# A change to a kernel

A Trainium2 kernel in Tile. Each change is traced through the code before it is run; then its result is given, and at the end why.

## The inputs

From the reference program:

~~~python
D_MODEL = 1024
BATCH = 1
SEQ = 256
DEPTH = 2
EXPAND = 2
WIDTH = EXPAND * D_MODEL
HEAD_DIM = 128
A_HEADS = WIDTH // HEAD_DIM
B_HEADS = WIDTH // HEAD_DIM
N_A = DEPTH // 2
N_B = DEPTH - N_A
CHUNK = 64
Q_BLOCK = 128
EPS = 1e-6
HEAD_DIM_2 = 64
A_HEADS_2 = 8
A_KV_HEADS = 2
A_WIDTH = A_HEADS_2 * HEAD_DIM_2
A_KV_WIDTH = A_KV_HEADS * HEAD_DIM_2
IDX_HEADS = 4
IDX_DIM = 64
IDX_SCALE = (IDX_HEADS * IDX_DIM) ** -0.5
TOPK_MAX = 256
POOL_WINDOWS = (2, 4, 8, 16)
POOL_GROUP = 128
POOL_WIDTH = POOL_GROUP * len(POOL_WINDOWS)
EVEN_MIX_WIDTH = A_WIDTH + POOL_WIDTH
EVEN_IN_COLS = A_WIDTH + 2 * A_KV_WIDTH + IDX_HEADS * IDX_DIM + IDX_DIM + IDX_HEADS + POOL_WIDTH
C_HEADS = 16
C_WIDTH = C_HEADS * HEAD_DIM_2
D_FF = -(-8 * D_MODEL // (3 * 256)) * 256
N_EVEN = (DEPTH + 1) // 2
N_ODD = DEPTH // 2
_drawn_inputs = setup_inputs
def setup_inputs(seed=0):
    out = dict(first_inputs(seed))
    for name, value in second_inputs(seed + 1).items():
        if name != "x":
            out[name + "_2"] = value
    return out
def setup_inputs(seed=0):
    import zlib
    import numpy as np
    out = dict(_drawn_inputs(seed))
    spreads = {}
    factors = {'norm_g': 4.352,
     'a_onorm_g': 6.526,
     'kv_mod_b': 7.15,
     'kv_norm_g': 8.0,
     'kv_fb': 3.01,
     'k_norm_g': 8.0,
     'b_q_norm_g': 8.0,
     'ev_q_norm_g_2': 5.831,
     'ev_k_norm_g_2': 8.0,
     'norm_ffn_g_2': 5.614,
     'ev_pool_scale_2': 5.528}
    for name, (base, spread) in spreads.items():
        noise = np.random.default_rng([zlib.crc32(name.encode()), seed]).standard_normal(out[name].shape)
        drawn = base * np.exp(spread * noise) if base else spread * noise
        out[name] = __import__('jax').numpy.asarray(drawn.astype(out[name].dtype))
    for name, factor in factors.items():
        out[name] = (out[name] * factor).astype(out[name].dtype)
    return out
~~~

## The kernel

This version passes the check below. Parts that the changes do not touch are left out, as marked.

~~~python
from collections import deque
import numpy as np
import concourse.bacc as bacc
import concourse.bass as bass
import concourse.tile as tile
from concourse import mybir
from concourse._compat import with_exitstack
from concourse.bass_utils import run_bass_kernel_spmd
F32 = mybir.dt.float32
F32R = mybir.dt.float32r
U32 = mybir.dt.uint32
AF = mybir.ActivationFunctionType
# ... lines 13 to 15 left out
T, D, W = 256, 1024, 2048
KD = D // 128
# ... lines 18 to 21 left out
EPS = 1e-6
# ... lines 23 to 28 left out
for _n, _w in (
    ("scale0", 8), ("shift0", 8), ("gate0", 8), ("scalekv", 8), ("shiftkv", 8),
    ("scale1", 8), ("shift1", 8), ("gate1", 8),
    ("g0", 8), ("gkv", 8), ("g1", 8), ("lb0", 16), ("lb1", 16), ("onorm", 16),
    ("kg", 1), ("qg", 1), ("mix0", 8), ("mix1", 8), ("ffn0", 8), ("ffn1", 8),
    ("evq", 1), ("evk", 1), ("pscale", 4), ("fb", 1),
):
    VEC[_n] = (sum(w for _, w in VEC.values()), _w)
NVEC = sum(w for _, w in VEC.values())
NADA = 64
# ... lines 39 to 45 stand in the diff
    spl_p = ctx.enter_context(tc.tile_pool(name="spl", bufs=3))
    big = ctx.enter_context(tc.tile_pool(name="big", bufs=1))
    tmp = ctx.enter_context(tc.tile_pool(name="tmp", bufs=1))
# ... lines 49 to 54 stand in the diff
            nc.sync.dma_start(out=t, in_=ap)
    def mark(label):
        mark.next = label
    mark.next = None
    def t2(tag, shape=(128, 512), bufs=None):
        room = {"D": 768, "Q": 544, "X": 768, "Z": 1280}.get(tag, 512)
        t = tmp.tile([128, room], F32, tag=tag, name=tag, bufs=bufs)[:, :int(np.prod(shape[1:]))]
        return t if len(shape) == 2 else t.rearrange("p (a b) -> p a b", a=shape[1])
    def ps(tag, bufs, shape=(128, 512)):
        return psum.tile(list(shape), F32, tag=tag, name="ps_" + tag, bufs=bufs)
    def gps():
        return ps("g", 4)
    def mm(o, l, r, start, stop_):
        i = pe.matmul(o, l, r, start=start, stop=stop_, skip_group_check=True)
        if mark.next:
            MARKS.append((i.ins.name, mark.next))
            mark.next = None
    def mm3(o, wh, wl, ah, al, first, last, weights_move=False):
        for n, (w, v) in enumerate(((wh, ah), (wh, al), (wl, ah))):
            l, r = (v, w) if weights_move else (w, v)
            mm(o, l, r, first and n == 0, last and n == 2)
    def f(x):
        return x.bitcast(F32)
    side = deque()
    def tick():
        for g in list(side):
            try:
                next(g)
            except StopIteration:
                side.remove(g)
# ... lines 85 to 87 left out
    class Stream:
# ... lines 89 to 92 left out
        def add(self, ap, n, ada=None):
            self.items.append((ap, n, ada))
# ... lines 95 to 99 left out
        def load(self, upto):
            while self.loaded <= min(upto, len(self.items) - 1):
                i = self.loaded
                ap, n, _ = self.items[i]
# ... lines 104 to 107 left out
        def do_split(self):
            i = self.split
            _, n, ada = self.items[i]
# ... lines 111 to 116 left out
            else:
# ... lines 118 to 120 left out
                dve.tensor_tensor(l[:, :n], t[:, :n], f(h)[:, :n], ALU.subtract)
# ... lines 122 to 131 left out
    ws = Stream()
    act.preload_act_table_set("natural_log_exp_and_others")
    vec = const.tile([128, NVEC], F32, name="vec")
    nc.sync.dma_start(out=vec, in_=a["vec"])
    xs = const.tile([128, KD, T], F32, name="xs")
    silu_c = tmp.tile([128, 1280], F32, tag="Z", name="silu_c", bufs=1)[:, 0:D]
    nc.scalar.dma_start(out=silu_c, in_=a["c"].to_broadcast([128, D]))
# ... lines 139 to 144 stand in the diff
    ada_acc = const.tile([128, NADA], F32, name="ada_acc")
    k_ada = 0
    for k in range(KD):
# ... lines 148 to 163 stand in the diff
    ws.add(a["wkw"], 544)
    for j in range(1, 6):
        ws.add(a["wev"][j], 2048)
    for j in range(4):
        ws.add(a["wevo"][j], 2048)
    for l in range(2):
# ... lines 170 to 173 left out
                ws.add(a["wodo"][j], 2048)
        for j in range(22):
            ws.add(a["wf"][l, j], 2048)
        for j in range(16):
# ... lines 178 to 183 stand in the diff
    pool.memset(seg, 1.0)
    pool.memset(seg.rearrange("p (c s) -> p c s", s=CHUNK)[:, :, 0:1], 0.0)
    ws.load(1)
    def silu_of(dst, z, e):
        act.activation(e, z, AF.Exp, scale=-1.0)
        act.activation(e, e, AF.Ln, bias=1.0)
        act.activation(e, e, AF.Exp, scale=-1.0)
        dve.tensor_tensor(dst, z, e, ALU.mult)
    ctmp = [t2("A"), t2("B")]
# ... lines 193 to 195 left out
    def rstd_ps(p, r, d, n=512, lnscale=None):
        act.activation(r, p, AF.Ln, bias=eps, scale=1.0 / d)
        if lnscale is None:
            act.activation(r, r, AF.Exp, scale=-0.5)
        else:
            act.activation(r, r, AF.Exp, scale=-0.5, bias=lnscale)
    lb = const.tile([128, NH], F32, name="lb")
    oml = const.tile([128, NH], F32, name="oml")
    lnk = const.tile([128, NH], F32, name="lnk")
    lt = const.tile([128, 3, NH], F32, name="lt")
    dve.tensor_tensor(lt[:, 2], V("lb0", 0, 16), V("lb1", 0, 16), ALU.max)
    dve.tensor_tensor(lt[:, 0], V("lb0", 0, 16), lt[:, 2], ALU.subtract)
    dve.tensor_tensor(lt[:, 1], V("lb1", 0, 16), lt[:, 2], ALU.subtract)
    act.activation(lt[:, 0:2], lt[:, 0:2], AF.Exp)
    dve.tensor_tensor(lt[:, 2], lt[:, 0], lt[:, 1], ALU.add)
    dve.reciprocal(lt[:, 2], lt[:, 2])
# ... lines 212 to 226 stand in the diff
        return h, l
    class Norm:
        def __init__(self, gain=None):
            self.gain = gain
            self.ssq = small.tile([128, T], F32, tag="ssq", name="ssq")
            self.n = 0
            if gain:
                self.h, self.l = new_a()
        def add(self, n):
            v = xs[:, n]
            if self.gain:
                g = V(self.gain, n)
                act.activation(self.h[:, n], v, AF.Identity, scale=g)
                dve.scalar_tensor_tensor(self.l[:, n], v, g, f(self.h)[:, n], ALU.mult, ALU.subtract)
            if self.n == 0:
                act.activation(self.ssq, v, AF.Square)
# ... lines 243 to 259 stand in the diff
        else:
            dve.scalar_tensor_tensor(xs[:, n], acc, gate[:, n:n + 1], xs[:, n], ALU.mult, ALU.add)
    def ada_cols(name, base, n, step):
        t = const.tile([128, n], F32, name="ada_" + name)
        dve.tensor_tensor(t, ada_acc[:, base:base + step * n].rearrange("p (k s) -> p k s", s=step)[:, :, 0], V(name, 0, n), ALU.add)
        return t
    def stream_f(h, l, p, act_h, act_l, ncols=256, k0=0, nk=KD):
        hv = h[:, :nk * ncols].rearrange("p (k n) -> p k n", n=ncols)
        lv = l[:, :nk * ncols].rearrange("p (k n) -> p k n", n=ncols)
        for k in range(nk):
            for n in range(0, ncols, 128):
                m = min(128, ncols - n)
                mm3(p[:m, 2 * n:2 * n + T], hv[:, k, n:n + m], lv[:, k, n:n + m], act_h[:, k], act_l[:, k], k == 0 and n == 0, k == nk - 1)
    def stream_t(h, l, p, act_h, act_l, c0=0, cw=256, ncols=256):
        hv = h[:, :KD * ncols].rearrange("p (k n) -> p k n", n=ncols)
        lv = l[:, :KD * ncols].rearrange("p (k n) -> p k n", n=ncols)
        for k in range(KD):
            for t in range(2):
                s = slice(128 * t, 128 * t + 128)
                mm3(p[:, cw * t:cw * (t + 1)], hv[:, k, c0:c0 + cw], lv[:, k, c0:c0 + cw], act_h[:, k, s], act_l[:, k, s], k == 0 and t == 0, k == KD - 1, weights_move=True)
    def out_proj(nk, oh, ol, done):
# ... lines 281 to 284 left out
        for c in range(nch - tail):
            h, l = ws.take()
            for kk in range(2):
                k = 2 * c + kk
                for n in range(KD):
                    s = slice(1024 * kk + 128 * n, 1024 * kk + 128 * n + 128)
                    mm3(acc[n], h[:, s], l[:, s], oh(k), ol(k), k == 0 and n % 2 == 0, False)
            tick()
        drain()
        last = [ws.take(c) for c in range(tail)]
        for n in (0, 2, 4, 6, 1, 3, 5, 7):
            for c in range(tail):
                for kk in range(2):
                    k = 2 * (nch - tail + c) + kk
                    h, l = last[c]
                    s = slice(1024 * kk + 128 * n, 1024 * kk + 128 * n + 128)
                    mm3(acc[n], h[:, s], l[:, s], oh(k), ol(k), False, k == nk - 1)
            done(n, acc[n])
    def finish_now():
        for n in range(KD):
            nc.sync.dma_start(out=out[:, n], in_=xs[:, n])
    p = ps("m", 1)
# ... lines 307 to 314 stand in the diff
    def modulated(k, r, scl, shf, h, l):
        t = small.tile([128, T], F32, tag="sq", name="hk")
        dve.scalar_tensor_tensor(t, xs[:, k], scl[:, k:k + 1], r, ALU.mult, ALU.mult)
        act.activation(t, t, AF.Identity, bias=shf[:, k:k + 1])
        act.activation(h[:, k], t, AF.Copy)
        dve.tensor_tensor(l[:, k], t, f(h)[:, k], ALU.subtract)
    att_ps = [ps("s", 2), ps("s", 2)]
    att_sb = const.tile([128, 2, 2, 384], F32, name="att_sb")
    pool.memset(att_sb, 0.0)
    for t in att_ps:
        dve.memset(t[64:128, 0:64], 0.0)
# ... lines 326 to 348 stand in the diff
        dve.tensor_tensor(c4(B), c4(A), bl.to_broadcast([128, 8, CHUNK]), ALU.subtract)
        st.update(A=A, B=B, C=Cc, D=Dd)
        return st
    def hgrn_head_b(j, st, pq):
        A, B, Cc, Dd = st["A"], st["B"], st["C"], st["D"]
        act.activation(Cc, Dd, AF.Exp)
        Q, X = t2("Q"), t2("X", (128, 2, 384))
        dve.tensor_tensor(Q, pq, Cc, ALU.mult)
        for h in range(2):
            s = slice(T * h, T * h + T)
            b = lnk[:, 2 * j + h:2 * j + h + 1]
            act.activation(A[:, s], A[:, s], AF.Exp, scale=-1.0, bias=b)
            act.activation(B[:, s], B[:, s], AF.Exp, scale=-1.0, bias=b)
        Qv = Q.rearrange("p (h c s) -> p h c s", h=2, s=CHUNK)
        dl = Cc.rearrange("p (h c s) -> p h c s", h=2, s=CHUNK)[:, :, :, CHUNK - 1:CHUNK]
# ... lines 364 to 368 left out
        st.update(Q=Q, X=X)
    def hgrn_rest(j, st, pv):
        A, B, Q, X = st["A"], st["B"], st["Q"], st["X"]
# ... lines 372 to 398 left out
    def head_norm(j, st, po):
        sq = t2("E")
        act.activation(sq, po, AF.Square)
        yield
        pm = ps("m", 1)
        mm(pm, ones, sq, True, True)
        rr = t2("F")
        rstd_ps(pm, rr, 128.0)
        on = t2("E")
        dve.tensor_tensor(on, po, rr, ALU.mult)
        dve.tensor_tensor(on, on, st["G"], ALU.mult)
        yield
        split_o(oh, ol, 2 * j, on)
    def split_o(h, l, k, v):
        act.copy(h[:, k:k + 2].rearrange("p k t -> p (k t)"), v)
        dve.tensor_tensor(l[:, k:k + 2].rearrange("p k t -> p (k t)"), v, f(h)[:, k:k + 2].rearrange("p k t -> p (k t)"), ALU.subtract)
    def gate_of(j, pg, gain):
        e, g = t2("C"), t2("G", bufs=2)
        act.activation(e, pg, AF.Exp, scale=-1.0)
        act.activation(e, e, AF.Ln, bias=1.0)
        act.activation(e, e, AF.Exp, scale=-1.0)
        if gain:
            for h in range(2):
                s = slice(T * h, T * h + T)
                dve.scalar_tensor_tensor(g[:, s], pg[:, s], V("onorm", 2 * j + h), e[:, s], ALU.mult, ALU.mult)
        else:
            dve.tensor_tensor(g, pg, e, ALU.mult)
# ... lines 426 to 432 stand in the diff
        h, l = ws.take()
        dve.scalar_tensor_tensor(scl0[:, k:k + 1], ada_acc[:, 2 * k:2 * k + 1], 1.0, V("scale0", k), ALU.add, ALU.add)
        dve.tensor_tensor(scl0[:, k:k + 1], scl0[:, k:k + 1], V("g0", k), ALU.mult)
        dve.tensor_tensor(shf0[:, k:k + 1], ada_acc[:, 2 * k + 1:2 * k + 2], V("shift0", k), ALU.add)
        modulated(k, r, scl0, shf0, hh, hl)
        for i, p in enumerate((pfz, pq, pv, pg)):
            for n in range(2):
                if i == 2:
                    s = slice(128 * n, 128 * n + 128)
                    mm3(p[:, 256 * n:256 * n + 256], h[:, 512:768], l[:, 512:768], hh[:, k, s], hl[:, k, s], k == 0 and n == 0, k == KD - 1, weights_move=True)
                else:
                    c = slice(256 * i + 128 * n, 256 * i + 128 * n + 128)
                    mm3(p[:, 256 * n:256 * n + 256], h[:, c], l[:, c], hh[:, k], hl[:, k], k == 0 and n == 0, k == KD - 1)
# ... lines 446 to 449 left out
    st = hgrn_head_a(0, pfz)
# ... lines 451 to 460 left out
    for j in range(1, 8):
        p = gps()
        h, l = ws.take()
        stream_f(h, l, p, hh, hl)
        st = hgrn_head_a(j, p)
        tick()
        p = gps()
        h, l = ws.take()
        stream_f(h, l, p, hh, hl)
        hgrn_head_b(j, st, p)
        tick()
        p = gps()
        h, l = ws.take()
        stream_t(h, l, p, hh, hl)
        rest = hgrn_rest(j, st, p)
        tick()
        p = gps()
        h, l = ws.take()
        stream_f(h, l, p, hh, hl)
        side.append(rest)
        tick()
        st["G"] = gate_of(j, p, True)
    mark("hgrn_out")
    gate0 = ada_cols("gate0", 16, 8, 1)
    shkv = ada_cols("shiftkv", 25, 8, 2)
    sckv = ada_cols("scalekv", 24, 8, 2)
    dve.tensor_scalar(sckv, sckv, 1.0, None, ALU.add)
    dve.tensor_tensor(sckv, sckv, V("gkv", 0, 8), ALU.mult)
    sh1 = ada_cols("shift1", 41, 8, 2)
# ... lines 490 to 496 stand in the diff
        nrm.add(n)
    out_proj(NH, lambda k: oh[:, k], lambda k: ol[:, k], done0)
    dump("oh", f(oh))
    dump("ol", f(ol))
# ... lines 501 to 507 stand in the diff
        modulated(k, r, sckv, shkv, kvh, kvl)
    for k in range(KD):
        modulated(k, r, sc1, sh1, hh, hl)
    wh, wl = ws.take()
    pf = ps("m", 1)
    for k in range(KD):
        s = slice(16 * k, 16 * k + 16)
        mm3(pf[:16, :T], wh[:, s], wl[:, s], kvh[:, k], kvl[:, k], k == 0, k == KD - 1)
    F = t2("F")[:16, 0:T]
    fe = t2("E")[:16].rearrange("p (a t) -> p a t", a=2)
    act.activation(fe[:, 0], pf[:16, :T], AF.Identity, bias=V("fb")[:16])
    act.activation(fe[:, 1], fe[:, 0], AF.Abs)
    act.activation(fe[:, 1], fe[:, 1], AF.Exp, scale=-1.0)
# ... lines 521 to 540 stand in the diff
        dve.tensor_reduce(mx[:, :, 1], sc[:, :, 128:384], AX.X, ALU.max, negate=True)
        for h in range(nheads):
# ... lines 543 to 562 stand in the diff
            pS = ps("s", 2)
# ... lines 564 to 574 stand in the diff
            pt = ps("s", 2)
            transposed(sc, h, pt)
            pts.append(pt)
        pT = att_sb[:, j % 2]
        for h in range(2):
            act.copy(pT[:, h], pts[h][:, 0:384])
        yield
        po = ps("o", 1)
        for h in range(2):
            s = slice(T * h, T * h + T)
            vh = slice(128 * h, 128 * h + 128)
            mm(po[:, s], v[:, 0, vh], pT[:, h, 0:256], True, False)
            mm(po[:, T * h + 128:T * h + T], v[:, 1, vh], pT[:, h, 256:384], False, True)
        on = t2("E")
        dve.tensor_tensor(on, po, st["G"], ALU.mult)
# ... lines 590 to 618 stand in the diff
            for b in range(2):
                pe.transpose(pt[:, 16 * b:16 * b + 16], F[:, 128 * b:128 * b + 128], C("ident")[:16, :16])
            dve.tensor_copy(Ft.rearrange("p b h -> p (b h)"), pt[:, 0:32])
        tick()
        h, l = ws.take()
        p = gps()
        stream_f(h, l, p, hh, hl)
        side.append(fox_queries(j, st, p))
        tick()
        h, l = ws.take()
        p = gps()
        stream_t(h, l, p, kvh, kvl)
        st["v"] = t2("Vv", (128, 2, 256), bufs=2)
        act.copy(st["v"], p.rearrange("p (t c) -> p t c", t=2))
        tick()
# ... lines 634 to 642 stand in the diff
        nrm.add(n)
    out_proj(NH, lambda k: oh[:, k], lambda k: ol[:, k], done1)
    if stop == "l1":
        return finish_now()
    def head_out(k, po):
        act.copy(oh[:, k], po[:, 0:T])
        dve.tensor_tensor(ol[:, k], po[:, 0:T], f(oh)[:, k], ALU.subtract)
    def pv64(po, v, vc, pT, h):
        ro = slice(64 * h, 64 * h + 64)
        mm(po[ro, 0:T], v[:, 0, vc:vc + 64], pT[:, h, 0:256], True, False)
        mm(po[ro, 128:T], v[:, 1, vc:vc + 64], pT[:, h, 256:384], False, True)
    def bc2(x):
        return x[:, None, :].to_broadcast([x.shape[0], 2, T])
    def h2(x):
        return x.rearrange("p (h t) -> p h t", h=2)
    mark("even")
    ah, al = nrm.h, nrm.l
    kz = t2("Z", (128, 1280))[:, 0:1024].rearrange("p (g h t) -> p g h t", g=2, h=2)
    pool.memset(kz[64:128, :, 0], 0.0)
    pool.memset(kz[0:64, :, 1], 0.0)
    poolw = t2("D")
    nc.scalar.dma_start(out=poolw, in_=a["poolw"])
    oh = big.tile([128, NH, T], F32R, name="oh")
    ol = big.tile([128, NH, T], F32R, name="ol")
# ... lines 667 to 676 stand in the diff
    ki = t2("Q", (128, 2, T))
    pool.memset(ki[64:128, 0], 0.0)
    pool.memset(ki[0:64, 1], 0.0)
    wi = small.tile([128, 2, 4], F32, tag="wi", name="wi")
# ... lines 681 to 695 stand in the diff
            pS = ps("s", 2)
            q0 = T * (h // 2)
# ... lines 698 to 704 stand in the diff
                else:
                    dve.scalar_tensor_tensor(score[:, s], work[:, s], w, score[:, s], ALU.mult, ALU.add)
        dve.tensor_tensor(work, score, C("MB"), ALU.add)
        m8 = small.tile([128, 8], F32, tag="m8", name="m8")
        w1, w0 = work[:, 128:384], work[64:128, 0:128]
        for i in range(8):
            dve.max(m8, w1)
            dve.match_replace(w1, m8, w1, TAKEN)
            if i == 3:
                yield
        yield
# ... lines 716 to 718 left out
        yield
        dve.tensor_scalar(sb[:, 128:384], w1, -2.0e38, FAR, ALU.is_gt, ALU.mult)
        pool.memset(sb[0:64, 0:128], 0.0)
        dve.tensor_scalar(sb[64:128, 0:128], w0, -2.0e38, FAR, ALU.is_gt, ALU.mult)
        dve.tensor_tensor(sb, sb, C("MB"), ALU.add)
    sel = select()
# ... lines 725 to 765 stand in the diff
        q = qn[j // 2][:, T * (j % 2):T * (j % 2) + T]
        sc = t2("X", (128, 2, 384))
        for h in range(2):
# ... lines 769 to 776 stand in the diff
        for h in range(2):
            pt = ps("s", 2)
            transposed(sc, h, pt)
            act.copy(pT[:, h], pt[:, 0:384])
        yield
        po = ps("o", 1)
# ... lines 783 to 785 left out
    def dsa_all():
        while sel in side:
            yield
        for j in range(4):
            yield from dsa(j)
    side.append(dsa_all())
    def pooled(i, u):
        pl = t2("B")
# ... lines 794 to 801 left out
            dve.tensor_tensor(c[:, 16:32], e, C("rc")[:, 16 * g:16 * g + 16], ALU.mult)
# ... lines 803 to 805 left out
        for n in range(2):
            g = 2 * i + n
            pm = ps("m", 1)
# ... lines 809 to 814 left out
    for j in range(2):
# ... lines 816 to 821 left out
        tick()
    mark("even_out")
    tick()
    nrm = Norm("ffn0")
    def done_plain(n, acc):
        residual(n, acc)
        nrm.add(n)
# ... lines 829 to 831 left out
    def ffn(nrm, layer):
        ah, al = nrm.h, nrm.l
        oh = big.tile([128, NH, T], F32R, name="oh")
        ol = big.tile([128, NH, T], F32R, name="ol")
        xh, xl = new_a()
        r = None
        def part(j):
            if 2 * j < NH:
# ... lines 840 to 854 stand in the diff
            dve.tensor_tensor(pl, h2(m), f(ph), ALU.subtract)
        for j in range(11):
            h, l = ws.take()
# ... lines 858 to 864 stand in the diff
            stream_f(h, l, p3, ah, al)
            side.append(half(j, p1, p3))
            tick()
        tick()
        for n in range(KD):
            p = gps()
            for i in range(2):
                h, l = ws.take()
                for kk in range(11):
                    k = 11 * i + kk
                    s = slice(128 * kk, 128 * kk + 128)
                    ph, pl = part(k // 2)
                    mm3(p[:, 0:T], h[:, s], l[:, s], ph[:, k % 2], pl[:, k % 2], k == 0, k == KF - 1)
                drain()
            yield n, p[:, 0:T]
    mark("ffn0")
    nxt = Norm("mix1")
    for n, acc in ffn(nrm, 0):
        residual(n, acc)
        nxt.add(n)
    nrm = nxt
# ... lines 886 to 891 stand in the diff
    pool.memset(kz[0:64, :, 1], 0.0)
    oh = big.tile([128, NH, T], F32R, name="oh")
    ol = big.tile([128, NH, T], F32R, name="ol")
    def rev(x):
        return bass.AP(tensor=x.tensor, offset=x.offset + 383, ap=[x.ap[0], [-1, 384]])
    def stick(g, i, q, v):
        X = t2("X", (128, 2, 384))
        Y = t2("D", (128, 2, 384))
        pS = [ps("s", 2) for _ in range(2)]
        for h in range(2):
            mm(pS[h][:, 0:128], q[:, T * i:T * i + 128], kz[:, i, h, 0:128], True, True)
            mm(pS[h][:, 128:384], q[:, T * i + 128:T * i + 256], kz[:, i, h], True, True)
        for h in range(2):
            act.activation(X[:, h], pS[h][:, 0:384], AF.Abs)
        act.activation(X, X, AF.Exp, scale=-1.0)
        act.activation(X, X, AF.Ln, bias=1.0)
        for h in range(2):
            dve.scalar_tensor_tensor(X[:, h], pS[h][:, 0:384], 0.0, X[:, h], ALU.max, ALU.add)
        for h in range(2):
            dve.tensor_tensor_scan(rev(Y[:, h]), rev(C("SM")), rev(X[:, h]), 0.0, ALU.mult, ALU.add)
            dve.tensor_tensor(Y[:, h], pS[h][:, 0:384], Y[:, h], ALU.subtract)
        act.activation(Y, Y, AF.Exp)
        yield
        pT = att_sb[:, i]
        for h in range(2):
            pt = ps("s", 2)
            transposed(Y, h, pt)
            dve.tensor_tensor(pT[:, h], pt[:, 0:384], C("MT"), ALU.mult)
        yield
        po = ps("o", 1)
        for h in range(2):
            pv64(po, v, 128 * i + 64 * h, pT, h)
        head_out(2 * g + i, po)
    for g in range(4):
        h, l = ws.take()
# ... lines 927 to 934 stand in the diff
        h, l = ws.take()
        p = gps()
        stream_f(h, l, p, ah, al)
        for rows, hf in ((lo, 0), (hi, 1)):
            dve.tensor_tensor(kz[rows, :, hf], h2(p)[rows], bc2(r[rows]), ALU.mult)
        tick()
        h, l = ws.take()
        p = gps()
        stream_t(h, l, p, ah, al)
        v = t2("Vv", (128, 2, 256), bufs=2)
        for b in range(2):
            act.activation(v[:, b], p[:, T * b:T * b + T], AF.Identity, scale=rt[:, b:b + 1])
        side.append(stick(g, 0, q, v))
        tick()
        side.append(stick(g, 1, q, v))
    mark("odd_out")
    nrm = Norm("ffn1")
# ... lines 952 to 958 left out
def _constants():
# ... lines 960 to 964 left out
    ident = np.eye(128)
    blk = (p // 64 == np.arange(128)[None, :] // 64) * 1.0
# ... lines 967 to 970 left out
    sm = (key <= query - 2) * 1.0
    mt = (tk < tq) * 1.0
    pos = np.arange(1, 17)
    rc = np.concatenate([1.0 / np.minimum(pos, w) for w in (2, 4, 8, 16)])[None, :] + np.zeros((128, 1))
    return np.ascontiguousarray(np.concatenate([ident, blk, mb, mi, sm, mt, rc], axis=1).astype(np.float32))
def _layout(i):
    A = {}
# ... lines 978 to 984 left out
    parts = dict(
        shift0=cols(mb[0][:D]), scale0=cols(mb[0][D:2 * D]), gate0=cols(mb[0][2 * D:]),
        shiftkv=cols(kvb[:D]), scalekv=cols(kvb[D:]),
        shift1=cols(mb[1][:D]), scale1=cols(mb[1][D:2 * D]), gate1=cols(mb[1][2 * D:]),
        g0=cols(ng[0]), gkv=cols(i["kv_norm_g"]), g1=cols(ng[1]),
        lb0=cols(i["a_lb_logits"][0]), lb1=cols(i["a_lb_logits"][1]), onorm=cols(i["a_onorm_g"][0]),
        kg=cols(i["k_norm_g"]), qg=cols(i["b_q_norm_g"][0]),
        mix0=cols(i["norm_mix_g_2"][0]), mix1=cols(i["norm_mix_g_2"][1]),
        ffn0=cols(i["norm_ffn_g_2"][0]), ffn1=cols(i["norm_ffn_g_2"][1]),
        evq=cols(np.tile(i["ev_q_norm_g_2"][0], 2)), evk=cols(np.tile(i["ev_k_norm_g_2"][0], 2)),
# ... lines 995 to 1013 left out
    def rows(w):
# ... lines 1015 to 1048 left out
~~~

## The check

Each version is built for the chip and then run in the instruction-level simulator with its race detector on. The run must end, and the outputs must be finite and agree with the reference within bounds. A version can fail by a data race, a semaphore race, a deadlock, NaN or inf, wrong values, a read of memory that it has not written, or a refusal by the build. The simulator fills memory that was never written with NaN and refuses most reads of bytes that still belong to an earlier tile. Tile gives a tile its slot at its first write; tiles of one tag take their slots in the order in which the code first writes them, while other ready work may be reordered; a deadlock over slots is found when the kernel is built.

## Change 1, to the kernel above

~~~diff
--- before.py
+++ after.py
@@ -39,7 +39,6 @@
 @with_exitstack
 def hybrid_kernel(ctx, tc, a, out, stop=None):
     nc = tc.nc
-    ctx.enter_context(tc.manual_schedule())
     pe, dve, act, pool = nc.tensor, nc.vector, nc.scalar, nc.gpsimd
     const = ctx.enter_context(tc.tile_pool(name="const", bufs=1))
     raw_p = ctx.enter_context(tc.tile_pool(name="raw", bufs=4))
@@ -49,6 +48,7 @@
     small = ctx.enter_context(tc.tile_pool(name="small", bufs=2))
     dram = ctx.enter_context(tc.tile_pool(name="dram", bufs=1, space=bass.MemoryType.DRAM))
     psum = ctx.enter_context(tc.tile_pool(name="ps", bufs=1, space=PSUM))
+    BLK = ((0, slice(0, 128), 128), (1, slice(128, 384), 256))
     def dump(name, ap):
         if DBG:
             t = nc.dram_tensor("dbg_" + name, ap.shape, F32, kind="ExternalOutput").ap()
@@ -139,6 +139,7 @@
     nc.sync.dma_start(out=xs, in_=a["x"])
     CW = a["cst"].shape[1]
     cst = const.tile([128, CW], F32, name="cst")
+    nc.scalar.dma_start(out=cst, in_=a["cst"])
     def V(name, i=0, n=1):
         o, w = VEC[name]
         return vec[:, o + i:o + i + n]
@@ -148,16 +149,23 @@
         ws.add(a["ada"][k], 2048, ada=2 * k)
         ws.add(a["wa0"][k], 1024)
     k_ada = 8
+    def add_ada():
+        nonlocal k_ada
+        ws.add(a["ada"][k_ada], 2048, ada=2 * k_ada)
+        k_ada += 1
     for j in range(28):
         ws.add(a["wa"][j], 2048)
-        if j >= 2 and k_ada < 32:
-            ws.add(a["ada"][k_ada], 2048, ada=2 * k_ada)
-            k_ada += 1
+        if j >= 2 and j % 2 == 0 and k_ada < 21:
+            add_ada()
     for j in range(8):
         ws.add(a["wao"][j], 2048)
+        if k_ada < 28:
+            add_ada()
     ws.add(a["wfl"], 128)
     for j in range(32):
         ws.add(a["wb"][j], 2048)
+        if j >= 8 and k_ada < 32:
+            add_ada()
     for j in range(8):
         ws.add(a["wbo"][j], 2048)
     ws.add(a["wev"][0], 2048)
@@ -178,6 +186,8 @@
             ws.add(a["wf2"][l, j], 1408)
     ones = const.tile([128, 128], F32, name="ones")
     eps = const.tile([128, 1], F32, name="eps")
+    mhalf = const.tile([128, 16], F32, name="mhalf")
+    pool.memset(mhalf, -0.5)
     seg = const.tile([128, 512], F32, name="seg")
     pool.memset(ones, 1.0)
     pool.memset(eps, EPS)
@@ -212,15 +222,27 @@
     dve.tensor_tensor(lb, lt[:, 0], lt[:, 2], ALU.mult)
     dve.tensor_scalar(oml, lb, -1.0, 1.0, ALU.mult, ALU.add)
     act.activation(lnk, oml, AF.Ln)
-    def sumsq_ps(src):
+    def C(name):
+        o = {"ident": 0, "blk": 128, "MB": 256, "MI": 640, "SM": 1024, "MT": 1408, "rc": 1792}[name]
+        w = {"ident": 128, "blk": 128, "MB": 384, "MI": 384, "SM": 384, "MT": 384, "rc": 64}[name]
+        return cst[:, o:o + w]
+    def rsqrt_small(m, n):
+        pool.tensor_tensor(m, m, mhalf[:, :n], ALU.pow)
+    def stream_r(p, both=True):
+        rt = small.tile([128, 2], F32, tag="rt", name="rt")
+        dve.tensor_scalar(rt, p[:, 0:2], 1.0 / D, EPS, ALU.mult, ALU.add)
+        rsqrt_small(rt, 2)
+        dg = small.tile([128, T], F32, tag="sq", name="dg")
+        for b in range(2):
+            dve.tensor_scalar(dg[:, 128 * b:128 * b + 128], C("ident"), rt[:, b:b + 1], None, ALU.mult)
         p = ps("m", 1)
-        for k, s in enumerate(src):
-            mm(p[:, :T], ones, s, k == 0, k == len(src) - 1)
-        return p
-    def new_r(p):
+        mm(p[:, :T], ones, dg, True, True)
         r = small.tile([128, T], F32, tag="r", name="r")
-        rstd_ps(p[:, :T], r, float(D))
-        return r
+        dve.tensor_copy(r, p[:, :T])
+        return r, rt
+    def token_sums(p, src, first, last):
+        for b in range(2):
+            mm(p[:, b:b + 1], src[:, 128 * b:128 * b + 128], ones[:, 0:1], first and b == 0, last)
     def new_a():
         h = big.tile([128, KD, T], F32R, tag="ah", name="ah", bufs=2)
         l = big.tile([128, KD, T], F32R, tag="al", name="al", bufs=2)
@@ -243,17 +265,15 @@
             else:
                 q = small.tile([128, T], F32, tag="sq", name="sq")
                 act.activation(q, v, AF.Square)
-                dve.tensor_tensor(self.ssq, self.ssq, q, ALU.add)
+                if self.n < KD - 1:
+                    dve.tensor_tensor(self.ssq, self.ssq, q, ALU.add)
+                self.last = q
             self.n += 1
         def r(self):
-            return new_r(sumsq_ps([self.ssq]))
-        def r_tok(self):
             p = ps("m", 1)
-            for i in range(2):
-                mm(p[:, i:i + 1], self.ssq[:, 128 * i:128 * i + 128], ones[:, 0:1], True, True)
-            r = small.tile([128, 2], F32, tag="rt", name="rt")
-            rstd_ps(p[:, 0:2], r, float(D))
-            return r
+            token_sums(p, self.ssq, True, False)
+            token_sums(p, self.last, False, True)
+            return stream_r(p)
     def residual(n, acc, gate=None):
         if gate is None:
             dve.tensor_tensor(xs[:, n], acc, xs[:, n], ALU.add)
@@ -307,8 +327,8 @@
     for k in range(KD):
         q = small.tile([128, T], F32, tag="sq", name="sq")
         act.activation(q, xs[:, k], AF.Square)
-        mm(p[:, :T], ones, q, k == 0, k == KD - 1)
-    r = new_r(p)
+        token_sums(p, q, k == 0, k == KD - 1)
+    r, _ = stream_r(p)
     hh, hl = new_a()
     scl0 = const.tile([128, KD], F32, name="scl0")
     shf0 = const.tile([128, KD], F32, name="shf0")
@@ -326,23 +346,20 @@
         dve.memset(t[64:128, 256:320], 0.0)
     oh = big.tile([128, NH, T], F32R, name="oh")
     ol = big.tile([128, NH, T], F32R, name="ol")
-    def C(name):
-        o = {"ident": 0, "blk": 128, "MB": 256, "MI": 640, "SM": 1024, "MT": 1408, "rc": 1792}[name]
-        w = {"ident": 128, "blk": 128, "MB": 384, "MI": 384, "SM": 384, "MT": 384, "rc": 64}[name]
-        return cst[:, o:o + w]
     def c4(x):
         return x.rearrange("p (c s) -> p c s", s=CHUNK)
     def hgrn_head_a(j, pfz):
         st = {}
         A, B, Cc, Dd = t2("A"), t2("B"), t2("C"), t2("D")
-        dve.tensor_scalar(A, pfz, -80.0, None, ALU.max)
-        act.activation(B, A, AF.Exp, scale=-1.0)
+        act.activation(B, pfz, AF.Abs)
+        act.activation(B, B, AF.Exp, scale=-1.0)
         act.activation(B, B, AF.Ln, bias=1.0)
-        act.activation(Cc, B, AF.Exp, scale=-1.0)
+        dve.scalar_tensor_tensor(A, pfz, 0.0, B, ALU.max, ALU.add)
+        dve.scalar_tensor_tensor(B, pfz, 0.0, B, ALU.min, ALU.subtract)
+        act.activation(Cc, B, AF.Exp)
         for h in range(2):
             s = slice(T * h, T * h + T)
             act.activation(Cc[:, s], Cc[:, s], AF.Ln, scale=oml[:, 2 * j + h:2 * j + h + 1], bias=lb[:, 2 * j + h:2 * j + h + 1])
-        dve.tensor_tensor(A, A, B, ALU.add)
         dve.tensor_tensor_scan(Dd, seg, Cc, 0.0, ALU.mult, ALU.add)
         dve.tensor_tensor(A, A, Dd, ALU.add)
         bl = c4(Dd)[:, :, CHUNK - 1:CHUNK]
@@ -426,7 +443,6 @@
         return g
     mark("hgrn")
     ws.ensure(3)
-    nc.scalar.dma_start(out=cst[:, :CW], in_=a["cst"])
     pfz, pq, pv, pg = gps(), gps(), gps(), gps()
     dump("r", r)
     for k in range(KD):
@@ -490,7 +506,6 @@
     sc1 = ada_cols("scale1", 40, 8, 2)
     dve.tensor_scalar(sc1, sc1, 1.0, None, ALU.add)
     dve.tensor_tensor(sc1, sc1, V("g1", 0, 8), ALU.mult)
-    gate1 = ada_cols("gate1", 56, 8, 1)
     nrm = Norm()
     def done0(n, acc):
         residual(n, acc, gate0)
@@ -501,7 +516,7 @@
     if stop == "l0":
         return finish_now()
     mark("fox")
-    r = nrm.r()
+    r, _ = nrm.r()
     kvh, kvl = new_a()
     hh, hl = new_a()
     for k in range(KD):
@@ -521,20 +536,14 @@
     act.activation(fe[:, 1], fe[:, 1], AF.Ln, bias=1.0)
     dve.scalar_tensor_tensor(fe[:, 1], fe[:, 0], 0.0, fe[:, 1], ALU.min, ALU.subtract)
     one16 = ones[:16, 0:1].to_broadcast([16, T])
+    dve.tensor_scalar(fe[:, 1], fe[:, 1], -1.0, None, ALU.mult)
     dve.tensor_tensor_scan(F, one16, fe[:, 1], 0.0, ALU.mult, ALU.add)
     Fd = dram.tile([16, T], F32, name="Fd")
     nc.scalar.dma_start(out=Fd, in_=F)
     Ft = const.tile([128, 2, 16], F32, name="Ft")
-    kscale = float(128.0 ** -0.5)
-    lnks = const.tile([128, 1], F32, name="lnks")
-    pool.memset(lnks, float(np.log(kscale)))
-    def fox_norm(p, sq, gain, dst, lnscale=None):
-        pm = ps("m", 1)
-        mm(pm, ones, sq, True, True)
-        rr = t2("F")
-        rstd_ps(pm, rr, 128.0, lnscale=lnscale)
-        dve.scalar_tensor_tensor(dst, p, V(gain), rr, ALU.mult, ALU.mult)
-    def softmax(sc, heads, bias_of, nheads=2):
+    qkg = const.tile([128, 1], F32, name="qkg")
+    dve.tensor_tensor(qkg, V("qg"), V("kg"), ALU.mult)
+    def softmax(sc, nheads=2):
         mx = small.tile([128, nheads, 2], F32, tag="mx", name="mx")
         sm = small.tile([128, nheads, 2], F32, tag="sm", name="sm")
         dve.tensor_reduce(mx[:, :, 0], sc[:, :, 0:128], AX.X, ALU.max, negate=True)
@@ -543,20 +552,20 @@
             for b, s in ((0, slice(0, 128)), (1, slice(128, 384))):
                 act.activation(sc[:, h, s], sc[:, h, s], AF.Exp, bias=mx[:, h, b:b + 1], accum_out=sm[:, h, b:b + 1])
         return sm
-    def normalize(sc, sm, nheads=2):
+    def normalize(sc, sm, nheads=2, by=1.0):
         dve.reciprocal(sm, sm)
         for h in range(nheads):
             for b, s in ((0, slice(0, 128)), (1, slice(128, 384))):
-                dve.tensor_scalar(sc[:, h, s], sc[:, h, s], sm[:, h, b:b + 1], None, ALU.mult)
+                dve.tensor_scalar(sc[:, h, s], sc[:, h, s], sm[:, h, b:b + 1], by, ALU.mult, ALU.mult)
     def transposed(sc, h, pt):
         for i in range(3):
             pe.transpose(pt[:, 128 * i:128 * i + 128], sc[:, h, 128 * i:128 * i + 128], C("ident"))
     def fox_rest(j, st):
-        kn, qn, v, Fb = st["kn"], st["qn"], st["v"], st["Fb"]
-        NF = st["NF"]
-        for h in range(2):
-            pool.tensor_tensor(NF[:, h, 0:128], C("MB")[:, 0:128], Fb[:, h, 0:128], ALU.subtract)
-            pool.tensor_tensor(NF[:, h, 128:384], C("MB")[:, 128:384], Fb[:, h], ALU.subtract)
+        kn, qn, v, rq, NF, Fb = (st[x] for x in ("kn", "qn", "v", "rq", "NF", "Fb"))
+        for h in range(2):
+            for b, s, w in BLK:
+                dve.scalar_tensor_tensor(
+                    NF[:, h, s], Fb[:, h, 0:w], Ft[:, b, 2 * j + h:2 * j + h + 1], C("MB")[:, s], ALU.subtract, ALU.add)
         yield
         sc = t2("X", (128, 2, 384))
         for h in range(2):
@@ -564,11 +573,11 @@
             q0 = T * h
             mm(pS[:, 0:128], qn[:, q0:q0 + 128], kn[:, q0:q0 + 128], True, True)
             mm(pS[:, 128:384], qn[:, q0 + 128:q0 + 256], kn[:, q0:q0 + 256], True, True)
-            for b, s in ((0, slice(0, 128)), (1, slice(128, 384))):
-                dve.scalar_tensor_tensor(sc[:, h, s], pS[:, s], Ft[:, b, 2 * j + h:2 * j + h + 1], NF[:, h, s], ALU.add, ALU.add)
-        yield
-        sm = softmax(sc, None, None)
-        normalize(sc, sm)
+            for b, s, _ in BLK:
+                dve.scalar_tensor_tensor(sc[:, h, s], pS[:, s], rq[:, 2 * h + b:2 * h + b + 1], NF[:, h, s], ALU.mult, ALU.add)
+        yield
+        sm = softmax(sc)
+        normalize(sc, sm, by=0.5)
         yield
         pts = []
         for h in range(2):
@@ -590,29 +599,54 @@
         yield
         split_o(oh, ol, 2 * j, on)
     def fox_keys(j, st, p):
-        sq = t2("A")
-        act.activation(sq, p, AF.Square)
-        yield
+        sq, ss = t2("A"), small.tile([128, 4], F32, tag="ssk", name="ssk")
+        for i in range(4):
+            s = slice(128 * i, 128 * i + 128)
+            act.activation(sq[:, s], p[:, s], AF.Square, accum_out=ss[:, i:i + 1])
+        dve.tensor_scalar(ss, ss, 1.0 / 128, EPS, ALU.mult, ALU.add)
+        rsqrt_small(ss, 4)
+        yield
+        kt = t2("F")
+        for i in range(4):
+            s = slice(128 * i, 128 * i + 128)
+            dve.tensor_scalar(kt[:, s], p[:, s], ss[:, i:i + 1], None, ALU.mult)
+        yield
+        pt = ps("s", 2)
+        for b in range(2):
+            for h in range(2):
+                pe.transpose(pt[:, T * h + 128 * b:T * h + 128 * b + 128], kt[:, T * b + 128 * h:T * b + 128 * h + 128], C("ident"))
         st["kn"] = t2("D")
-        fox_norm(p, sq, "kg", st["kn"])
+        act.activation(st["kn"], pt, AF.Identity, scale=qkg)
     def fox_queries(j, st, p):
         sq = t2("B")
         act.activation(sq, p, AF.Square)
-        yield
         st["qn"] = t2("Q")
+        act.copy(st["qn"], p)
+        yield
         z = t2("Z", (128, 1280))
         st["NF"], st["Fb"] = z[:, 0:768].rearrange("p (h t) -> p h t", h=2), z[:, 768:1280].rearrange("p (h t) -> p h t", h=2)
         nc.scalar.dma_start(out=st["Fb"], in_=Fd[2 * j:2 * j + 2, :].rearrange("h t -> (h t)")[None, :].to_broadcast([128, 512]).rearrange("p (h t) -> p h t", h=2))
-        fox_norm(p, sq, "qg", st["qn"], lnscale=lnks)
+        pm = ps("m", 1)
+        for i in range(4):
+            mm(pm[:, i:i + 1], sq[:, 128 * i:128 * i + 128], ones[:, 0:1], True, True)
+        rq = small.tile([128, 4], F32, tag="rq", name="rq")
+        dve.tensor_scalar(rq, pm[:, 0:4], 128.0 * EPS, None, ALU.add)
+        rsqrt_small(rq, 4)
+        st["rq"] = rq
         yield
         yield from fox_rest(j, st)
+    def tanh_gate(pg):
+        e, g = t2("C"), t2("G", bufs=2)
+        act.activation(e, pg, AF.Tanh, scale=0.5)
+        dve.scalar_tensor_tensor(g, e, 1.0, pg, ALU.add, ALU.mult)
+        return g
     oh = big.tile([128, NH, T], F32R, name="oh")
     ol = big.tile([128, NH, T], F32R, name="ol")
     for j in range(8):
         st = {}
         h, l = ws.take()
         p = gps()
-        stream_f(h, l, p, kvh, kvl)
+        stream_t(h, l, p, kvh, kvl)
         side.append(fox_keys(j, st, p))
         if j == 0:
             pt = ps("o", 1)
@@ -634,9 +668,10 @@
         h, l = ws.take()
         p = gps()
         stream_f(h, l, p, hh, hl)
-        st["G"] = gate_of(j, p, False)
+        st["G"] = tanh_gate(p)
         tick()
     mark("fox_out")
+    gate1 = ada_cols("gate1", 56, 8, 1)
     nrm = Norm("mix0")
     def done1(n, acc):
         residual(n, acc, gate1)
@@ -667,10 +702,11 @@
     h, l = ws.take()
     p = gps()
     stream_f(h, l, p, ah, al)
-    r = nrm.r()
-    rt = nrm.r_tok()
+    r, rt = nrm.r()
+    rt2 = small.tile([128, 2], F32, tag="rt2", name="rt2")
+    dve.tensor_tensor(rt2, rt, rt, ALU.mult)
     qi = t2("A")
-    dve.tensor_tensor(h2(qi), h2(p), bc2(r), ALU.mult)
+    act.copy(qi, p)
     h, l = ws.take()
     p = gps()
     stream_f(h, l, p, ah, al, ncols=68)
@@ -681,15 +717,15 @@
     wr = small.tile([128, T], F32, tag="sq", name="wr")
     dve.tensor_tensor(ki[0:64, 0], p[0:64, 0:T], r[0:64], ALU.mult)
     dve.tensor_tensor(ki[64:128, 1], p[0:64, 0:T], r[0:64], ALU.mult)
-    dve.tensor_tensor(wr[64:68], p[64:68, 0:T], r[64:68], ALU.mult)
+    dve.tensor_copy(wr[64:68], p[64:68, 0:T])
     sb = t2("C")[:, 0:384]
-    BL = ((0, slice(0, 128)), (1, slice(128, 384)))
     def select():
         yield
         pt = ps("m", 1)
         for b in range(2):
             pe.transpose(pt[:, 4 * b:4 * b + 4], wr[64:68, 128 * b:128 * b + 128], C("ident")[64:68, 64:68])
-        dve.tensor_scalar(wi.rearrange("p b h -> p (b h)"), pt[:, 0:8], float(256 ** -0.5), None, ALU.mult)
+        for b in range(2):
+            dve.tensor_scalar(wi[:, b], pt[:, 4 * b:4 * b + 4], rt2[:, b:b + 1], float(256 ** -0.5), ALU.mult, ALU.mult)
         X = t2("X", (128, 2, 384))
         score, work = X[:, 0], X[:, 1]
         for h in range(4):
@@ -698,7 +734,7 @@
             mm(pS[:, 0:128], qi[:, q0:q0 + 128], ki[:, h % 2, 0:128], True, True)
             mm(pS[:, 128:384], qi[:, q0 + 128:q0 + 256], ki[:, h % 2], True, True)
             act.activation(work, pS[:, 0:384], AF.Relu)
-            for b, s in BL:
+            for b, s, _ in BLK:
                 w = wi[:, b, h:h + 1]
                 if h == 0:
                     dve.tensor_scalar(score[:, s], work[:, s], w, None, ALU.mult)
@@ -725,41 +761,61 @@
     side.append(sel)
     tick()
     h, l = ws.take()
-    pk, pv = gps(), gps()
-    hv, lv = (x.rearrange("p (k n) -> p k n", n=256) for x in (h, l))
-    for k in range(KD):
-        mm3(pk[:, 0:T], hv[:, k, 0:128], lv[:, k, 0:128], ah[:, k], al[:, k], k == 0, k == KD - 1)
-    stream_t(h, l, pv, ah, al, c0=128, cw=128)
+    pkv = gps()
+    stream_t(h, l, pkv, ah, al)
     v = t2("Vv", (128, 2, 256), bufs=2)
     for b in range(2):
-        act.activation(v[:, b, 0:128], pv[:, 128 * b:128 * b + 128], AF.Identity, scale=rt[:, b:b + 1])
-    def ev_norm(dst_of, n, p, gain, lnscale=None):
-        x, sq = t2("E"), t2("B")
-        if n == 1:
-            dve.tensor_tensor(x[:, :T], p[:, :T], r, ALU.mult)
-        else:
-            dve.tensor_tensor(h2(x), h2(p), bc2(r), ALU.mult)
-        act.activation(sq[:, :n * T], x[:, :n * T], AF.Square)
+        act.activation(v[:, b, 0:128], pkv[:, T * b + 128:T * b + T], AF.Identity, scale=rt[:, b:b + 1])
+    lo, hi = slice(0, 64), slice(64, 128)
+    evg = const.tile([128, 1], F32, name="evg")
+    dve.tensor_tensor(evg, V("evq"), V("evk"), ALU.mult)
+    def ev_keys():
+        sq, ss = t2("B"), small.tile([128, 4], F32, tag="ssk", name="ssk")
+        for b in range(2):
+            for g in range(2):
+                s = slice(T * b + 64 * g, T * b + 64 * g + 64)
+                act.activation(sq[:, s], pkv[:, s], AF.Square, scale=rt[:, b:b + 1], accum_out=ss[:, 2 * b + g:2 * b + g + 1])
+        dve.tensor_scalar(ss, ss, 1.0 / 64, EPS, ALU.mult, ALU.add)
+        rsqrt_small(ss, 4)
+        kt = t2("F")
+        for b in range(2):
+            dve.tensor_scalar(ss[:, 2 * b:2 * b + 2], ss[:, 2 * b:2 * b + 2], rt[:, b:b + 1], None, ALU.mult)
+            for g in range(2):
+                s = slice(T * b + 64 * g, T * b + 64 * g + 64)
+                dve.tensor_scalar(kt[:, 128 * b + 64 * g:128 * b + 64 * g + 64], pkv[:, s], ss[:, 2 * b + g:2 * b + g + 1], None, ALU.mult)
+        yield
+        pt = ps("s", 2)
+        for b in range(2):
+            pe.transpose(pt[:, 128 * b:128 * b + 128], kt[:, 128 * b:128 * b + 128], C("ident"))
+        for g, rows in ((0, lo), (1, hi)):
+            for hf, out_rows in ((0, lo), (1, hi)):
+                dve.tensor_scalar(kz[out_rows, g, hf], pt[rows, 0:T], evg[rows], None, ALU.mult)
+    side.append(ev_keys())
+    tick()
+    qn, rqs = [], []
+    def ev_queries(p, q, rq):
+        sq = t2("B")
+        act.activation(sq, p, AF.Square)
+        act.copy(q, p)
         yield
         pm = ps("m", 1)
-        mm(pm[:, :n * T], C("blk"), sq[:, :n * T], True, True)
-        rr = t2("F")
-        rstd_ps(pm[:, :n * T], rr[:, :n * T], 64.0, lnscale=lnscale)
-        for dst, rows in dst_of:
-            dve.scalar_tensor_tensor(dst, x[rows, :n * T], V(gain)[rows], rr[rows, :n * T], ALU.mult, ALU.mult)
-    lo, hi, al_ = slice(0, 64), slice(64, 128), slice(0, 128)
-    side.append(ev_norm([(kz[lo, 0, 0], lo), (kz[hi, 0, 1], lo), (kz[lo, 1, 0], hi), (kz[hi, 1, 1], hi)], 1, pk, "evk"))
-    tick()
-    lneighth = const.tile([128, 1], F32, name="lneighth")
-    pool.memset(lneighth, float(np.log(0.125)))
-    qn = []
+        for b in range(2):
+            for i in range(2):
+                o = 4 * b + 2 * i
+                mm(pm[:, o:o + 2], sq[:, T * i + 128 * b:T * i + 128 * b + 128], C("blk")[:, 0:128:64], True, True)
+        for b in range(2):
+            dve.tensor_scalar(rq[:, b], pm[:, 4 * b:4 * b + 4], rt2[:, b:b + 1], 64.0 * EPS, ALU.mult, ALU.add)
+        rsqrt_small(rq.rearrange("p b h -> p (b h)"), 8)
+        for b in range(2):
+            dve.tensor_scalar(rq[:, b], rq[:, b], rt[:, b:b + 1], None, ALU.mult)
     for j in range(2):
         h, l = ws.take()
         p = gps()
         stream_f(h, l, p, ah, al)
-        q = t2("G", bufs=2)
+        q, rq = t2("G", bufs=2), small.tile([128, 2, 4], F32, tag="rqe", name="rqe")
         qn.append(q)
-        side.append(ev_norm([(q, al_)], 2, p, "evq", lnscale=lneighth))
+        rqs.append(rq)
+        side.append(ev_queries(p, q, rq))
         tick()
     def dsa(j):
         g = j // 2
@@ -769,8 +825,10 @@
             pS = ps("s", 2)
             mm(pS[:, 0:128], q[:, 0:128], kz[:, g, h, 0:128], True, True)
             mm(pS[:, 128:384], q[:, 128:256], kz[:, g, h], True, True)
-            dve.tensor_tensor(sc[:, h], pS[:, 0:384], sb, ALU.add)
-        sm = softmax(sc, None, None)
+            for b, s, _ in BLK:
+                w = rqs[j // 2][:, b, 2 * (j % 2) + h:2 * (j % 2) + h + 1]
+                dve.scalar_tensor_tensor(sc[:, h, s], pS[:, s], w, sb[:, s], ALU.mult, ALU.add)
+        sm = softmax(sc)
         normalize(sc, sm)
         yield
         pT = att_sb[:, j % 2]
@@ -840,15 +898,12 @@
                 return oh[:, 2 * j:2 * j + 2], ol[:, 2 * j:2 * j + 2]
             return xh[:, 2 * j - NH:2 * j - NH + 2], xl[:, 2 * j - NH:2 * j - NH + 2]
         def half(j, p1, p3):
-            u, e = t2("A"), t2("B")
+            u = t2("A")
             dve.tensor_tensor(h2(u), h2(p1), bc2(r), ALU.mult)
-            act.activation(e, u, AF.Exp, scale=-1.0)
-            act.activation(e, e, AF.Ln, bias=1.0)
-            act.activation(e, e, AF.Exp, scale=-1.0)
+            act.activation(u, u, AF.Silu)
             yield
             m = t2("C")
             dve.tensor_tensor(h2(m), h2(p3), bc2(r), ALU.mult)
-            dve.tensor_tensor(u, u, e, ALU.mult)
             dve.tensor_tensor(m, m, u, ALU.mult)
             ph, pl = part(j)
             act.copy(ph, h2(m))
@@ -858,7 +913,7 @@
             p1 = gps()
             stream_f(h, l, p1, ah, al)
             if j == 0:
-                r = nrm.r()
+                r, _ = nrm.r()
             tick()
             h, l = ws.take()
             p3 = gps()
@@ -886,6 +941,7 @@
     if stop == "f0":
         return finish_now()
     mark("odd")
+    tc.keep_in_program_order(act.preload_act_table_set("natural_log_exp_and_others"))
     ah, al = nrm.h, nrm.l
     kz = t2("Z", (128, 1280))[:, 0:1024].rearrange("p (g h t) -> p g h t", g=2, h=2)
     pool.memset(kz[64:128, :, 0], 0.0)
@@ -927,8 +983,7 @@
         p = gps()
         stream_f(h, l, p, ah, al)
         if g == 0:
-            r = nrm.r()
-            rt = nrm.r_tok()
+            r, rt = nrm.r()
         q = t2("G", bufs=2)
         dve.scalar_tensor_tensor(h2(q), h2(p), 0.125, bc2(r), ALU.mult, ALU.mult)
         tick()
~~~

### Trace

1. The hunks, in order.
   - `tc.manual_schedule()` is removed, so ready work may be reordered.
   - `BLK` is added. The `cst` DMA moves to right after the tile is made.
   - The `ada` items of `ws` are redistributed over the `wa`, `wao` and `wb` loops.
   - `mhalf`, `rsqrt_small`, `stream_r` and `token_sums` replace `sumsq_ps`, `new_r` and `r_tok`. Tags: `rt`, `sq`, `r`, PSUM `m`.
   - `Norm.add` keeps its last square apart, and `Norm.r` returns a pair.
   - `C` is defined earlier. `hgrn_head_a` uses a softplus form.
   - `gate1` moves from before the first `out_proj` to `fox_out`.
   - Fox: `F` changes sign, `qkg`, `rq` and `ss` are new, keys come token-major, the gate is Tanh with `by=0.5`.
   - Even: `rt2`, `ev_keys` and `ev_queries`, with scales moved into the scores.
   - FFN: Silu. Odd: a table preload, and `r, rt = nrm.r()`.

2. The `ada` stream, counted by hand. Item k is added with `ada=2 * k_ada` and width 2048, which is two columns of D = 1024, and 32 items fill `NADA = 64` columns. So item k supplies `ada_acc` columns 2k and 2k+1.
   - Items 0 to 7 go with `wa0`.
   - In the `wa` loop, `j >= 2 and j % 2 == 0 and k_ada < 21` is met at j = 2, 4, ..., 26. That is 13 items, 8 to 20, the last after `wa[26]`.
   - In the `wao` loop, `k_ada < 28` adds item 21 after `wao[0]`, item 24 after `wao[3]` and item 27 after `wao[6]`.
   - In the `wb` loop, items 28 to 31 follow `wb[8]` to `wb[11]`.
   - The total is 32, so no item is lost.

3. Who reads those columns, and when? During the first eight steps, `ada_acc[:, 2 * k:2 * k + 1]` and its neighbour need item k, which precedes `wa0[k]`; that closes. After `mark("hgrn_out")`:
   - `gate0 = ada_cols("gate0", 16, 8, 1)` reads columns 16 to 23, items 8 to 11. Written.
   - `shkv` and `sckv` read columns 24 to 39, items 12 to 19. Written.
   - `sh1 = ada_cols("shift1", 41, 8, 2)` reads 41, 43, ..., 55, and `sc1 = ada_cols("scale1", 40, 8, 2)` reads 40, 42, ..., 54. These need items 20 to 27.
   - Only `gate1` (columns 56 to 63, items 28 to 31) was moved. `sh1` and `sc1` still stand before `out_proj(NH, ...)`, which is what takes `wao`.

4. Can the stream have run far enough ahead? The head loop `for j in range(1, 8)` takes four chunks a trip, 28 in all, exactly `wa[0]` to `wa[27]`. At `sh1` no `wao` chunk has been taken. The bodies of `take`, `load` and `do_split` are partly left out, so the exact look-ahead is not visible. The items are handled by the running indices `self.loaded` and `self.split`, and the split pool is `spl` with `bufs=3`. Reaching item 27 means splitting `wao[0]` to `wao[6]`, seven weight chunks, with none consumed. Three slots cannot hold them. A look-ahead of two or three chunks reaches items 21 to 23 at most, so at least columns 48 to 55 are unwritten at the read.

5. Could something else fill those bytes? The allocation `ada_acc = const.tile([128, NADA], F32, name="ada_acc")` is followed by `k_ada = 0`, with no memset printed there. Can the freer scheduler rescue it? No: dependencies follow the program's accesses, so a later write of column 54 is ordered after the earlier read by `sc1`. In the old code, one item after each `wa[j]` from j = 2 put item 31 after `wa[25]`, ahead of all these reads. The new order breaks that. `sc1` and `sh1` then enter `modulated(k, r, sc1, sh1, hh, hl)`. An unseen zero fill would make the values wrong instead.

6. `silu_c` and tag `Z`. `silu_c` sits in the single `Z` slot, and `fox_queries` writes `t2("Z", (128, 1280))` on trip j = 0. Items 28 to 31 are multiplied by c's silu, presumably from `silu_c` (those lines are left out), and follow `wb[8]` to `wb[11]`, trip j = 2. Is that a slot cycle? The first fox `z` must wait for those late reads.
   - Trip 1's query copy needs only the first trip's score matmuls, which need `qn` and `kn` but not `z`. The trip-1 tiles `v` and `G` have second buffers.
   - On trip 2, keys (`F`), queries (`Q`), values (`Vv`) and gate (`G`) stall, holding four `g` banks, and there are four. So PE can still consume `wb[8]` to `wb[11]`, the items can split, and `z` is freed.
   - With reordering allowed, the printed lines do not close a cycle. It remains a possible deadlock, since the stream's scratch is unseen.

7. `token_sums` in one PSUM bank. The first matmul has `first and b == 0`. It clears the bank's bits, as the Trainium skill's PSUM page says of `first_mm`. Column 1 then finds its bit clear and overwrites, and later squares add. In `Norm.r`, `ssq` holds squares 0 to 6 and `last` the eighth, so nothing is counted twice. Closed.

8. `pool.tensor_tensor(m, m, mhalf[:, :n], ALU.pow)`: both operands are SBUF tiles, `mhalf` is memset before use, and n is at most 8 of 16. GpSimd touches no PSUM here. The Trainium skill does not say whether GpSimd has pow.

9. Fox algebra. `rq = (sum + 128 eps)^-0.5` is the reciprocal rms times 128^-0.5, the old `kscale`. With `F` negated, `Fb - Ft + MB` equals the old `Ft - Fb + MB`. The gate `(tanh(p/2) + 1) * p` is twice the silu, and `by=0.5` restores it. Keys: `kt` at `T * b + 128 * h` is transposed to `T * h + 128 * b`, head-major as the scores read it. All close.

10. Even algebra. `pm` columns are `4b + 2i + g`, and `rqs` is indexed `2 * (j % 2) + h`, which agrees. `sum * rt2 + 64 eps`, then power -0.5 and times `rt`, gives the query norm times 1/8. `wr` unscaled and `qi` unscaled are compensated by `rt2` in `wi`, since Relu commutes with a positive scale. In `ev_keys`, `evg[rows]` matches `pt[rows]`. Closed.

11. The cst move: the DMA precedes the first `C("ident")` read in `stream_r`. FFN Silu replaces the three activations and the product with the same value. Closed.

12. Ranking. The `Z` slot wait is only possible. The read of `ada_acc` columns up to 55 by `sh1` and `sc1`, ahead of items that lie behind as many as seven untaken `wao` chunks, holds on every schedule. The forecast is a read of memory not yet written, seen as NaN in the fox layer's modulation if it is not refused at the read.

Verdict before the run: it reads memory that it has not written, or goes out of bounds (chance of passing: 6 in 100).

### Result

The version read memory that it had not written, or went out of bounds.

~~~text
RuntimeError: Attempt to read data for sbuf tensor ada_acc_87 (id: 10) accessed memory that's partially uninitialized
~~~

## Trying a fix

Step 3 found this fault: the message's `ada_acc_87` (id: 10) is the `ada_acc` tile, partly unwritten when `sh1` and `sc1` read columns 40 to 55. Both reads must follow `out_proj`'s last `wao` chunk, as `gate1` already follows its own items.

~~~diff
--- before.py
+++ after.py
@@ -503,8 +503,4 @@
     dve.tensor_scalar(sckv, sckv, 1.0, None, ALU.add)
     dve.tensor_tensor(sckv, sckv, V("gkv", 0, 8), ALU.mult)
-    sh1 = ada_cols("shift1", 41, 8, 2)
-    sc1 = ada_cols("scale1", 40, 8, 2)
-    dve.tensor_scalar(sc1, sc1, 1.0, None, ALU.add)
-    dve.tensor_tensor(sc1, sc1, V("g1", 0, 8), ALU.mult)
     nrm = Norm()
     def done0(n, acc):
@@ -517,4 +513,8 @@
         return finish_now()
     mark("fox")
+    sh1 = ada_cols("shift1", 41, 8, 2)
+    sc1 = ada_cols("scale1", 40, 8, 2)
+    dve.tensor_scalar(sc1, sc1, 1.0, None, ALU.add)
+    dve.tensor_tensor(sc1, sc1, V("g1", 0, 8), ALU.mult)
     r, _ = nrm.r()
     kvh, kvl = new_a()
~~~

Item 27 precedes `wao[7]`, which `out_proj` has taken by then, so columns 40 to 55 are likely written, the split bodies being left out. No tile is added, and the first use in `modulated` comes later. The `Z` wait of step 6 seems to have passed the build, since the message is about a read of data. Later layers may still hide a value fault. Chance of passing: 83 in 100.

The patched version passed the check.

The pass confirms that with `sh1` and `sc1` read after `out_proj` the missing columns are written; the patched version was not run on a chip. The patch cures the fault and keeps the thinner `ada` order. "Both reads must follow" the last `wao` chunk asks too much: item 27 suffices, and it precedes `wao[7]`. Adding items 21 to 27 among the `wa` chunks would be another place to mend; it was not tried.

## Why change 1 failed

The deciding rule is that a read that precedes, in program order, the writes it needs cannot be rescued by a scheduler that keeps that order. Before the change, one item after each `wa` chunk from j = 2 to j = 25 protected these reads.

On a chip (not run) the same order would feed stale bytes into the modulation, so the values would be wrong.

The trace in hindsight. The forecast was right, and steps 2, 3 and 5 decided it. Step 4's bound, "items 21 to 23 at most", rested on the left-out bodies of `take` and `load`; the message confirms only that part was unwritten. Step 12 left open whether the read would be refused or would show as NaN: it was refused. Step 6's possible `Z` deadlock rested on unseen scratch; the patched version keeps those chunks and that tile and still builds, so it is settled. Step 8's doubt over pow on GpSimd is settled for build and simulator only, since the patched version keeps `rsqrt_small`.

To carry over. When chunks of a streamed operand are moved later, recount for every reader of its result the last chunk it needs against the chunks whose results are written before that read in program order. Each reader that comes too early, not only the last one, must move later, or its chunks must come earlier.
